# A change to a kernel

A Trainium2 kernel in raw Bass. Each change is traced through the code before it is run; then its result is given, and at the end why.

## The inputs

From the reference program:

~~~python
D_MODEL = 1024
BATCH = 1
SEQ = 256
DEPTH = 2
HEAD_DIM = 64
A_HEADS = D_MODEL // (4 * HEAD_DIM)
A_VDIM = 2 * HEAD_DIM
B_HEADS = D_MODEL // (2 * HEAD_DIM)
C_HEADS = D_MODEL // HEAD_DIM
Q_BLOCK = 128
N_GROUPS = 4
EXPERTS_PER_GROUP = 4
N_EXPERTS = N_GROUPS * EXPERTS_PER_GROUP
TOP_K = 2
D_EXPERT = D_MODEL
MOE_BLOCK = 128
EPS = 1e-6
N_EVEN = (DEPTH + 1) // 2
N_ODD = DEPTH // 2
kernel_name = 'hybrid_diff_stickbreak_fox_hmoe'
_drawn_inputs = setup_inputs
def setup_inputs(seed: int = 0) -> dict:
    key = jax.random.key(seed)
    ks = iter(jax.random.split(key, 32))
    nrm = lambda shape, scale: jax.random.normal(next(ks), shape, jnp.float32) * scale
    gain = lambda shape: 1.0 + nrm(shape, 0.02)
    d = D_MODEL
    return {
        'x': nrm((BATCH, SEQ, d), 1.0),
        'norm_mix_g': gain((DEPTH, d)),
        'norm_ffn_g': gain((DEPTH, d)),
        'ab_w_in': nrm((N_EVEN, d, 3 * d), d ** -0.5),
        'a_q_gain': gain((N_EVEN, HEAD_DIM)),
        'a_k_gain': gain((N_EVEN, HEAD_DIM)),
        'a_lam_q1': nrm((N_EVEN, HEAD_DIM), 0.1),
        'a_lam_k1': nrm((N_EVEN, HEAD_DIM), 0.1),
        'a_lam_q2': nrm((N_EVEN, HEAD_DIM), 0.1),
        'a_lam_k2': nrm((N_EVEN, HEAD_DIM), 0.1),
        'a_subln_g': gain((N_EVEN, A_VDIM)),
        'ab_w_out': nrm((N_EVEN, d, d), d ** -0.5),
        'c_w_in': nrm((N_ODD, d, 3 * d + C_HEADS), d ** -0.5),
        'c_b_f': jax.random.uniform(next(ks), (N_ODD, C_HEADS), jnp.float32, 2.0, 5.0),
        'c_q_gain': gain((N_ODD, HEAD_DIM)),
        'c_k_gain': gain((N_ODD, HEAD_DIM)),
        'c_w_out': nrm((N_ODD, d, d), d ** -0.5),
        'moe_w_group': nrm((DEPTH, d, N_GROUPS), d ** -0.5),
        'moe_b_group': nrm((DEPTH, N_GROUPS), 0.01),
        'moe_w_router': nrm((DEPTH, d, N_EXPERTS), d ** -0.5),
        'moe_b_router': nrm((DEPTH, N_EXPERTS), 0.01),
        'moe_w_gate': nrm((DEPTH, N_EXPERTS, d, D_EXPERT), d ** -0.5),
        'moe_w_up': nrm((DEPTH, N_EXPERTS, d, D_EXPERT), d ** -0.5),
        'moe_w_down': nrm((DEPTH, N_EXPERTS, D_EXPERT, d), D_EXPERT ** -0.5),
    }
def setup_inputs(seed=0):
    import zlib
    import numpy as np
    out = dict(_drawn_inputs(seed))
    spreads = {}
    factors = {'a_lam_k2': 3.506,
     'c_q_gain': 8.0,
     'c_k_gain': 5.213,
     'moe_b_group': 4.358,
     'moe_b_router': 5.781}
    for name, (base, spread) in spreads.items():
        noise = np.random.default_rng([zlib.crc32(name.encode()), seed]).standard_normal(out[name].shape)
        drawn = base * np.exp(spread * noise) if base else spread * noise
        out[name] = __import__('jax').numpy.asarray(drawn.astype(out[name].dtype))
    for name, factor in factors.items():
        out[name] = (out[name] * factor).astype(out[name].dtype)
    return out
~~~

## The kernel

This version passes the check below. Parts that the changes do not touch are left out, as marked.

~~~python
import math
from contextlib import ExitStack
# ... lines 3 to 8 stand in the diff
ACT = mybir.ActivationFunctionType
AX_X = mybir.AxisListType.X
P = 128
D = 1024
T = 256
NT = T // P
NC = D // P
HALF = D // 2
SUB = NC // 2
COLS = 512
UNITS = 6
UNIT = SUB * D
HD = 64
A_HEADS, B_HEADS, C_HEADS = 4, 8, 16
JOBS = 8
N_GROUPS, PER_GROUP = 4, 4
N_EXPERTS = N_GROUPS * PER_GROUP
NR = N_GROUPS + N_EXPERTS
RING = 8
# ... lines 28 to 40 left out
PLAN = [EVEN_UNITS, ODD_UNITS]
class LayerSignals:
    def __init__(self, nc, ctx, layer):
        def sem(name):
            return ctx.enter_context(nc.semaphore(f"{name}_{layer}"))
        self.squares_summed = sem("squares_summed")
        self.rsq_in = sem("rsq_in")
        self.rsq_guess = sem("rsq_guess")
# ... lines 49 to 54 stand in the diff
        self.sumsq_psum = sem("sumsq_psum")
        self.root_done = sem("root_done")
# ... lines 57 to 63 left out
        self.pt_act = sem("pt_act")
        self.o_psum = sem("o_psum")
# ... lines 66 to 79 stand in the diff
        self.xt_ready = sem("xt_ready")
        self.gate_exp = sem("gate_exp")
# ... lines 82 to 93 left out
        self.unit_loaded = [sem(f"unit_loaded{u}") for u in range(RING)]
        self.unit_used = [sem(f"unit_used{u}") for u in range(RING)]
# ... lines 96 to 101 left out
        else:
            self.pt_dve = sem("pt_dve")
            self.forget_psum = sem("forget_psum")
            self.forget_abs = sem("forget_abs")
            self.forget_ln = sem("forget_ln")
            self.cum_ready = sem("cum_ready")
def trunk(nc, x, norm_mix_g, norm_ffn_g, ab_w_in, a_q_gain, a_k_gain, a_lam_q1, a_lam_k1, a_lam_q2,
          a_lam_k2, a_subln_g, ab_w_out, c_w_in, c_b_f, c_q_gain, c_k_gain, c_w_out, moe_w_group,
          moe_b_group, moe_w_router, moe_b_router, moe_w_gate, moe_w_up, moe_w_down, out):
    with ExitStack() as ctx:
        def sb(name, shape, dt=F32):
# ... lines 113 to 124 stand in the diff
        probs = sb("probs", [P, 4, SW])
        pT = sb("pT", [P, 4, SW])
        pT_flat = pT[:, :, :].rearrange("p a b -> p (a b)")
        squares = [pT_flat[:, COLS * i:COLS * (i + 1)] for i in range(2)]
# ... lines 129 to 151 left out
        lam_s = sb("lam_s", [P, 4])
        neg_lam = sb("neg_lam", [P, 1])
        wf3 = sb("wf3", [P, NC, 96])
        b_f = sb("b_f", [96, 1])
# ... lines 156 to 165 left out
        forget = [probs_flat[0:96, T * i:T * (i + 1)] for i in range(5)]
# ... lines 167 to 171 left out
        rt = v_flat[:, 64:64 + 14 * NT * 4].rearrange("p (k t n) -> p k t n", k=14, t=NT)
        picked = v_flat[:, 192:224].rearrange("p (t g e) -> p t g e", t=NT, g=N_GROUPS)
        chosen_f = v_flat[:, 224:256].rearrange("p (t e) -> p t e", t=NT)
        weight_of = v_flat[:, 256:256 + NT * (ROUNDS * N_EXPERTS + 1)].rearrange("p (t e) -> p t e", t=NT)
        chosen_bf = sb("chosen_bf", [P, NT, N_EXPERTS], BF16)
# ... lines 177 to 189 left out
        bank = [ctx.enter_context(nc.psum_tensor(f"bank{i}", [P, COLS], F32)) for i in range(8)]
        ACC, GATE, UP, Y, MISC = bank[0:4], bank[4], bank[5], bank[6], bank[7]
        O_BANK, SUM_BANK = bank[6], bank[7]
# ... lines 193 to 200 left out
        forget_loaded = sem("forget_loaded")
        forget_zeroed = sem("forget_zeroed")
        tables_made = sem("tables_made")
        lam_sums = sem("lam_sums")
# ... lines 205 to 210 stand in the diff
        CONSTS = 16
        GAINS, PARAMS = 16 * 8, 16 * 13
        ROUTER, FORGET, WIN = 16 * 12, 16 * 9, 16 * 2
        w_in = [ab_w_in[0], c_w_in[0]]
        w_out = [ab_w_out[0], c_w_out[0]]
        norm_steps = [sum(2 for k, _ in units if k == "norm") for units in PLAN]
        SUBLN = 4
        def is_b(layer, job):
            return layer == 0 and job >= A_HEADS
# ... lines 220 to 228 stand in the diff
            names = ("mix", "qk", "sub", "ffn") if layer == 0 else ("mix", "qk", "ffn")
            return names.index(which) + 1
        def place(k, u):
            return (UNITS * k + u) % RING, (UNITS * k + u) // RING
        def turns(quad, k):
            return quad * QUAD + k
        def used(s, quad, k, u):
            slot, lap = place(k, u)
# ... lines 237 to 248 left out
        def _(sp):
            for t in range(NT):
                sp.dma_start(x_sb[:, t, :], x[0, t * P:(t + 1) * P, :]).then_inc(x_loaded, 16)
            def load(dst, src, signal):
                sp.dma_start(dst, src).then_inc(signal, 16)
            def load_win(layer, u):
                for h in range(2):
                    sp.dma_start(win_view(u)[:, SUB * h:SUB * (h + 1), :],
# ... lines 257 to 268 stand in the diff
                        load(dst[:, i, SUB * h:SUB * (h + 1)],
                             g[i].rearrange("(h p s) -> h p s", h=2, s=SUB)[h], gains_loaded)
            for u in range(UNITS):
                load_win(0, u)
            for i, (q, k) in enumerate(((a_q_gain, a_k_gain), (c_q_gain, c_k_gain))):
                for j, g in enumerate((q, k)):
                    for m in range(2):
                        load(g_qk[HD * m:HD * (m + 1), i, j:j + 1],
                             g[0].rearrange("(p a) -> p a", a=1), params_loaded)
# ... lines 278 to 284 stand in the diff
                for w, c, n in ((moe_w_group, 0, N_GROUPS), (moe_w_router, N_GROUPS, N_EXPERTS)):
                    for h in range(2):
                        load(w_rt[:, i, SUB * h:SUB * (h + 1), c:c + n], rows(w[i])[h],
                             router_loaded)
            sp.wait_ge(forget_zeroed, 2)
            for g in range(3):
                load(b_f[32 * g:32 * g + C_HEADS, :], c_b_f[0].rearrange("(p a) -> p a", a=1),
                     forget_loaded)
                for h in range(2):
                    load(wf3[:, SUB * h:SUB * (h + 1), 32 * g:32 * g + C_HEADS],
                         rows(c_w_in[0])[h, :, :, 3 * D:3 * D + C_HEADS], forget_loaded)
            for layer in range(LAYERS):
                s = layers[layer]
# ... lines 298 to 305 stand in the diff
                sp.wait_ge(s.slots_ready, 1)
                last_quad = sp.value_load(last_quads[0:1, layer:layer + 1],
                                          min_val=N_EXPERTS // QUAD - 1,
                                          max_val=ROUNDS * N_EXPERTS // QUAD - 1)
                with sp.Fori(0, last_quad) as quad:
                    first = (quad & (N_EXPERTS // QUAD - 1)) * QUAD
                    for i in range(LAPS * RING):
                        k, u = (RING + i) // UNITS, (RING + i) % UNITS
                        sp.wait_ge(s.unit_used[i % RING], quad * LAPS + (i // RING + 1))
# ... lines 315 to 320 left out
                for i in range((LAPS - 1) * RING):
                    k, u = (RING + i) // UNITS, (RING + i) % UNITS
                    sp.wait_ge(s.unit_used[i % RING], last_quad * LAPS + (i // RING + 1))
                    load_unit(layer, i % RING, u, N_EXPERTS - QUAD + k)
                if layer + 1 < LAYERS:
                    for u in range(UNITS):
                        sp.wait_ge(s.unit_used[u], last_quad * LAPS + LAPS)
                        load_win(layer + 1, u)
            for q in range(4):
                sp.wait_ge(layers[-1].moe_out, q + 1)
                t, h = q // 2, q % 2
                sp.dma_start(out[0, t * P:(t + 1) * P, HALF * h:HALF * (h + 1)],
                             x_sb[:, t, HALF * h:HALF * (h + 1)]).then_inc(out_stored, 16)
            sp.wait_ge(out_stored, 64)
        @block.gpsimd
        def _(pool):
            steps = [0]
            def own(ins):
                steps[0] += 1
                ins.then_inc(pool_step, 1)
                pool.wait_ge(pool_step, steps[0])
# ... lines 342 to 385 left out
            for g in range(3):
                part = sel_head[32 * g:32 * (g + 1), :]
# ... lines 388 to 392 left out
        def _(act):
            act.preload_act_table_set("natural_log_exp_and_others")
            steps = [0]
            def own(ins):
                steps[0] += 1
                ins.then_inc(act_step, 1)
                act.wait_ge(act_step, steps[0])
# ... lines 400 to 405 stand in the diff
                act.activation(root_y[0:r, 0:c], root_ln[0:r, 0:c], ACT.Exp, scale=-0.5
                               ).then_inc(s.rsq_guess, 1)
            def slots_free(layer, j):
                s = layers[layer]
# ... lines 410 to 413 left out
            def exponentials(layer, j):
                s = layers[layer]
                for m in range(2):
                    slot = 2 * (j % 2) + m
                    if is_b(layer, j):
# ... lines 419 to 426 left out
                        act.activation(z, z, ACT.Ln, bias=1.0).then_inc(s.b_ln, 1)
# ... lines 428 to 432 left out
                    for i in range(NT):
                        k = 2 * m + i
                        last = act.activation(probs[:, slot, map_cols(i)], b[:, map_cols(i)], ACT.Exp,
                                              bias=nmax[:, j % 2, k:k + 1],
                                              accum_out=rsum[:, j % 2, k:k + 1])
                    last.then_inc(s.exp_done, 1)
            def second(layer, j):
                s = layers[layer]
                if is_b(layer, j):
                    slots_free(layer, j)
                    for m in range(2):
                        slot = 2 * (j % 2) + m
# ... lines 445 to 451 left out
                act.activation(pT[:, 2 * (j % 2), :], bank[0][:, 0:SW], ACT.Copy).then_inc(s.pt_act, 1)
            def output(layer, j):
                s = layers[layer]
                act.wait_ge(s.o_psum, j + 1)
                act.activation(oT[:, j, :], O_BANK[:, 0:T], ACT.Copy).then_inc(s.o_ready, 1)
# ... lines 457 to 460 left out
            for layer in range(LAYERS):
                s = layers[layer]
                for t in range(NT):
                    if layer == 0:
                        act.wait_ge(x_loaded, 16 * NT)
                    else:
# ... lines 467 to 475 stand in the diff
                            act.wait_ge(s.sumsq_psum, done - 1)
                        c = first + 2 * (j % 2)
                        act.activation(squares[done % 2],
# ... lines 479 to 492 stand in the diff
                    if i < JOBS:
# ... lines 494 to 498 left out
                for t in range(NT):
# ... lines 500 to 509 stand in the diff
                                          max_val=ROUNDS * N_EXPERTS // QUAD - 1)
                with act.Fori(0, last_quad + 1) as quad:
                    for k in range(QUAD):
                        act.wait_ge(*used(s, quad, k, 1))
                        act.activation(gate_e, GATE[:, :], ACT.Exp, scale=-1.0).then_inc(s.gate_exp, 1)
                        act.wait_ge(s.giveT_psum, turns(quad, k + 1))
                        act.activation(giveT, GATE[:, 0:T], ACT.Copy).then_inc(s.giveT_ready, 1)
                        act.wait_ge(*used(s, quad, k, 5))
                        act.activation(y_sb, Y[:, :], ACT.Copy).then_inc(s.y_ready, 1)
        @block.vector
        def _(dve):
            steps = [0]
            def own(ins):
                steps[0] += 1
                ins.then_inc(dve_step, 1)
                dve.wait_ge(dve_step, steps[0])
            ts, tt, stt = nc.vector.tensor_scalar, nc.vector.tensor_tensor, nc.vector.scalar_tensor_tensor
            def root(s, n, src, r, c, count):
                xs, ys, tmp = root_x[0:r, 0:c], root_y[0:r, 0:c], root_t[0:r, 0:c]
                ts(xs, src, 1.0 / count, EPS, ALU.mult, ALU.add).then_inc(s.rsq_in, 1)
# ... lines 530 to 533 left out
            def normalise(layer, which, table):
# ... lines 535 to 543 left out
                for g in range(4):
                    t, h = g // 2, g % 2
                    dve.wait_ge(s.ht_psum, 4 * n + g + 1)
                    tt(hT[:, SUB * h:SUB * (h + 1), P * t:P * (t + 1)],
                       bank[2 + g][:, :].rearrange("p (c t) -> p c t", c=SUB),
                       gains(table, layer, h, P), ALU.mult).then_inc(s.ht_ready, 1)
            def make_tables():
# ... lines 551 to 557 left out
                nc.vector.tensor_reduce(lam_s[:, 0:2], lam_prod, AX_X, ALU.add).then_inc(lam_sums, 1)
# ... lines 559 to 562 left out
                dve.wait_ge(lam_exp, 1)
                own(tt(neg_lam[:, :], lam_s[:, 3:4], lam_s[:, 2:3], ALU.subtract))
                own(ts(neg_lam[:, :], neg_lam[:, :], -LAM_INIT, None, ALU.add))
            def first(layer, j):
# ... lines 567 to 569 left out
                for m in range(2):
                    slot = 2 * (j % 2) + m
# ... lines 572 to 578 left out
            def second(layer, j):
                s = layers[layer]
                slot = 2 * (j % 2)
# ... lines 582 to 610 left out
            def third(layer, j):
                s = layers[layer]
                if layer == 0:
                    return
                dve.wait_ge(s.t_psum, maps_before(layer, j) + 2)
# ... lines 616 to 626 stand in the diff
                own(nc.vector.tensor_tensor_scan(z, ones_bf[0:96, 0:1].to_broadcast([96, T]), lf, 0.0,
                                                 ALU.mult, ALU.add))
                own(nc.vector.tensor_copy(cum[0][:, :], z))
                own(tt(z, z, cum[0][:, :], ALU.subtract))
                own(nc.vector.tensor_copy(cum[1][:, :], z))
                own(tt(z, z, cum[1][:, :], ALU.subtract))
                own(nc.vector.tensor_copy(cum[2][:, :], z))
                for g in range(3):
                    r = slice(32 * g, 32 * (g + 1))
                    nc.vector.tensor_copy(cum_pos[r, :], cum[g][r, :])
                    last = ts(cum_neg[r, :], cum[g][r, :], -1.0, None, ALU.mult)
                last.then_inc(s.cum_ready, 1)
            def first_of(row_max, values, out_ap):
                own(tt(rt[:, 3], values, spread(row_max, [P, NT, 4]), ALU.is_equal))
                d = desc4[:, :].rearrange("p (a k) -> p a k", a=1).to_broadcast([P, NT, 4])
                own(tt(rt[:, 4], rt[:, 3], d, ALU.mult))
                own(nc.vector.tensor_reduce(rt[:, 5, :, 0:1], rt[:, 4], AX_X, ALU.max))
                own(tt(out_ap, d, spread(rt[:, 5, :, 0:1], [P, NT, 4]), ALU.is_equal))
# ... lines 645 to 658 stand in the diff
                for t in range(NT):
                    last = tt(picked[:, t], experts[:, t], in_group[:, t], ALU.mult)
                own(last)
                own(reduce(rt[:, 7], picked[:, :, :, :].rearrange("p t g e -> p t e g"), AX_X, ALU.add))
                own(reduce(rt[:, 8, :, 0:1], rt[:, 7], AX_X, ALU.max))
                first_of(rt[:, 8, :, 0:1], rt[:, 7], rt[:, 9])
                own(stt(rt[:, 10], rt[:, 9], NEG, rt[:, 7], ALU.mult, ALU.add))
# ... lines 666 to 675 stand in the diff
                own(tt(rt[:, 3], rt[:, 9], spread(rt[:, 13, :, 2:3], [P, NT, 4]), ALU.mult))
                own(tt(rt[:, 4], rt[:, 11], spread(rt[:, 13, :, 3:4], [P, NT, 4]), ALU.mult))
                own(tt(rt[:, 3], rt[:, 3], rt[:, 4], ALU.add))
                own(tt(rt[:, 4], rt[:, 9], rt[:, 11], ALU.add))
                for t in range(NT):
                    def over_groups(value):
                        return value[:, t:t + 1, :].to_broadcast([P, N_GROUPS, PER_GROUP])
                    tt(chosen_f[:, t].rearrange("p (g e) -> p g e", g=N_GROUPS), in_group[:, t],
                       over_groups(rt[:, 4]), ALU.mult)
# ... lines 685 to 696 stand in the diff
                for r in range(ROUNDS):
                    last = ts(slot_of[:, :, N_EXPERTS * r:N_EXPERTS * (r + 1)],
# ... lines 699 to 706 left out
            own(nc.vector.memset(wf3[:, :, :], 0.0))
            nc.vector.memset(b_f[:, :], 0.0).then_inc(forget_zeroed, 1)
            nc.vector.memset(slot_of[:, :, ROUNDS * N_EXPERTS:], -1.0).then_inc(forget_zeroed, 1)
# ... lines 710 to 719 stand in the diff
                    else:
                        c = at + 2 * (j % 2)
                        dst = qkT[:, c:c + 2, :].rearrange("p a b -> p (a b)")
                    if kind == "scaled":
                        ts(dst, bank[j % 2][:, :], SCALE, None, ALU.mult).then_inc(s.proj_out, 1)
                    else:
                        nc.vector.tensor_copy(dst, bank[j % 2][:, :]).then_inc(s.proj_out, 1)
                    if j == norm_steps[layer]:
                        dve.wait_ge(s.sumsq_psum, norm_steps[layer])
# ... lines 729 to 733 left out
                    if j >= first_spread:
                        for g in range(applied, min(spreads, applied + 4)):
                            dve.wait_ge(s.root_spread, g + 1)
                            is_k = 1 if 2 * g >= spreads else 0
                            q2 = qkT[:, 2 * g:2 * g + 2, :].rearrange("p a b -> p (a b)")
# ... lines 739 to 746 stand in the diff
                        root(s, roots_before(layer, "sub"), SUM_BANK[0:32, 0:T], 32, T, P
                             ).then_inc(s.root_done, 1)
# ... lines 749 to 762 left out
                for q in range(4):
                    dve.wait_ge(s.out_psum, q + 1)
                    xq = x_sb[:, q // 2, HALF * (q % 2):HALF * (q % 2 + 1)]
                    tt(xq, bank[2 + q][:, :], xq, ALU.add).then_inc(s.x_mixed, 1)
# ... lines 767 to 795 left out
                with dve.Fori(0, last_quad + 1) as quad:
                    for k in range(QUAD):
                        make_take(turns(quad, k + 1))
                        dve.wait_ge(s.gate_exp, turns(quad, k + 1))
                        ts(sig, gate_e, 1.0, None, ALU.add).then_inc(s.gate_plus, 1)
# ... lines 801 to 803 left out
                        tt(sig, GATE[:, :], sig, ALU.mult).then_inc(s.gate_act, 1)
                        dve.wait_ge(s.gate_act, turns(quad, k + 1))
                        dve.wait_ge(*used(s, quad, k, 3))
                        tt(hid, UP[:, :], sig, ALU.mult).then_inc(s.hid_ready, 1)
# ... lines 808 to 819 left out
        def _(pe):
            mm = nc.tensor.matmul
            def tokens_across(s, n):
                for g in range(4):
# ... lines 824 to 828 left out
                    last.then_inc(s.ht_psum, 1)
            def scores(layer, j):
# ... lines 831 to 838 left out
                if is_b(layer, j):
# ... lines 840 to 843 left out
                    for m in range(2):
                        r = slice(HD * m, HD * (m + 1))
                        mm(banks[m][:, T:SW], qkT[r, ck, P:T], qkT[r, cq, P:T], start=False,
                           stop=False, skip_group_check=True).then_inc(s.scores_psum, 1)
                    return
                for m in range(2):
                    if layer == 0:
                        mm(banks[m][:, 0:SW], ident_bf[:, :], bias_a[:, j, :], start=True, stop=False,
                           skip_group_check=True)
                        continue
                    mm(banks[m][:, 0:SW], ident_bf[:, :], mask_causal[:, :], start=True, stop=False,
                       skip_group_check=True)
                    head = sel_head[:, 2 * j + m:2 * j + m + 1]
                    for i in range(NT):
# ... lines 858 to 860 left out
                        mm(banks[m][:, map_cols(i)], cum_pos[:, P * i:P * (i + 1)],
                           head.to_broadcast([96, keys]), start=False, stop=False,
                           skip_group_check=True)
                for i in range(NT):
                    for m in range(2):
                        r = slice(HD * m, HD * (m + 1))
                        last = mm(banks[m][:, map_cols(i)], qkT[r, cq, P * i:P * (i + 1)],
                                  qkT[r, ck, 0:P * (i + 1)], start=False, stop=(i == NT - 1),
                                  skip_group_check=True)
                        if i == NT - 1:
                            last.then_inc(s.scores_psum, 1)
            def across(layer, j):
                s = layers[layer]
                n = maps_before(layer, j)
                for m in range(maps_before(layer, j + 1) - n):
                    slot = 2 * (j % 2) + m
                    pe.wait_ge(s.p_ready, n + m + 1)
                    if is_b(layer, j):
                        b, soft = bank[2 + slot], pT[:, slot, :]
                        mm(b[:, 0:SW], neg_from[:, :], soft, start=False, stop=False,
                           skip_group_check=True)
                        mm(b[:, P:T], neg_ones[:, :], soft[:, T:SW], start=False, stop=False,
                           skip_group_check=True)
                        mm(b[:, 0:SW], ident_bf[:, :], mask_strict[:, :], start=False, stop=True,
                           skip_group_check=True).then_inc(s.t_psum, 1)
# ... lines 886 to 892 left out
            def weighted_values(layer, j):
# ... lines 894 to 903 left out
                slot = 2 * (j % 2)
                if layer == 0 and j < A_HEADS:
                    heads = [(slice(0, P), P * j, P)]
                else:
                    at = HALF + P * (j - A_HEADS) if layer == 0 else P * j
# ... lines 909 to 920 left out
            for layer in range(LAYERS):
# ... lines 922 to 927 stand in the diff
                        if g >= 4:
# ... lines 929 to 935 left out
                        last.then_inc(s.root_spread, 1)
# ... lines 937 to 959 stand in the diff
                        for half in range(2):
                            c = 2 * (j - 1) + half
                            last = mm(SUM_BANK[0:32, 0:T], slide[:, 30 - 2 * c:62 - 2 * c],
# ... lines 963 to 965 left out
                    if j >= STEPS - 2:
                        if j == STEPS - 2:
                            pe.wait_ge(s.root_done, 1)
                        upto = min(normed, spreads + 4)
# ... lines 970 to 980 stand in the diff
                pe.wait_ge(s.root_applied, normed)
# ... lines 982 to 991 left out
                if layer == 0:
                    pe.wait_ge(s.root_done, 2)
                    for g in range(2):
                        for c in range(2):
                            h = 2 * g + c
                            last = mm(bank[g][:, T * c:T * (c + 1)],
                                      ident[0:32, h:h + 1].to_broadcast([32, P]), root_y[0:32, :],
# ... lines 999 to 1012 stand in the diff
                pe.wait_ge(s.ht_ready, 8)
                if layer == 0:
                    pe.wait_ge(router_loaded, ROUTER)
                for i in range(NT):
# ... lines 1017 to 1035 stand in the diff
                        k = c % SUB
                        for t in range(NT):
                            last = mm(b[:, P * k:P * (k + 1)], by_chunk(t, c // SUB, k),
                                      take[:, t, :], start=(t == 0), stop=(t == NT - 1))
                    last.then_inc(s.gathered, 1)
                def two_halves(b, left, quad, turn, units):
                    for h, u in enumerate(units):
                        slot, lap = place(turn, u)
                        pe.wait_ge(s.unit_loaded[slot], quad * (LAPS * 16)
# ... lines 1045 to 1050 left out
                        last.then_inc(s.unit_used[slot], 1)
# ... lines 1052 to 1057 left out
                with pe.Fori(0, last_quad + 1) as quad:
                    for k in range(QUAD):
# ... lines 1060 to 1074 left out
                        for c in range(SUB):
                            part = hid.rearrange("p (q s) -> p s q", s=SUB)[:, c, :]
# ... lines 1077 to 1083 left out
                        for t in range(NT):
                            for half in range(2):
                                r = slice(SLOTS * half, SLOTS * (half + 1))
                                last = mm(ACC[2 * t + half][:, :], giveT[r, P * t:P * (t + 1)],
                                          y_sb[r, :], start=False, stop=False,
                                          skip_group_check=True)
# ... lines 1090 to 1094 left out
def kernel(**inputs):
# ... lines 1096 to 1100 left out
    for name in INPUTS:
        a = np.ascontiguousarray(inputs[name])
        arrays[f"in_{name}"] = a
        args.append(nc.dram_tensor(f"in_{name}", a.shape, mybir.dt.from_np(a.dtype),
                                   kind="ExternalInput").ap())
    args.append(nc.dram_tensor("out_0", (1, T, D), F32, kind="ExternalOutput").ap())
# ... lines 1107 to 1109 left out
~~~

## The check

Each version is built for the chip and then run in the instruction-level simulator with its race detector on. The run must end, and the outputs must be finite and agree with the reference within bounds. A version can fail by a data race, a semaphore race, a deadlock, NaN or inf, wrong values, a read of memory that it has not written, or a refusal by the build. The simulator fills memory that was never written with NaN and refuses most reads of bytes that still belong to an earlier tile.

## Change 1, to the kernel above

~~~diff
--- before.py
+++ after.py
@@ -3,6 +3,7 @@
 import concourse.bass as bass
 from concourse import mybir
 F32 = mybir.dt.float32
+F32R = mybir.dt.float32r
 BF16 = mybir.dt.bfloat16
 I32 = mybir.dt.int32
 ALU = mybir.AluOpType
@@ -49,6 +50,10 @@
         self.hn_ready = sem("hn_ready")
         self.ht_psum = sem("ht_psum")
         self.ht_ready = sem("ht_ready")
+        self.h_high = sem("h_high")
+        self.h_low = sem("h_low")
+        self.w_high = sem("w_high")
+        self.w_low = sem("w_low")
         self.proj_psum = sem("proj_psum")
         self.proj_out = sem("proj_out")
         self.squared = sem("squared")
@@ -66,14 +71,6 @@
         self.o_ready = sem("o_ready")
         self.out_psum = sem("out_psum")
         self.x_mixed = sem("x_mixed")
-        self.logits_psum = sem("logits_psum")
-        self.logits_ready = sem("logits_ready")
-        self.rt_shift = sem("rt_shift")
-        self.rt_exp = sem("rt_exp")
-        self.rt_gap = sem("rt_gap")
-        self.rt_gap_exp = sem("rt_gap_exp")
-        self.chosen = sem("chosen")
-        self.rank_psum = sem("rank_psum")
         self.slots_ready = sem("slots_ready")
         self.take_ready = sem("take_ready")
         self.gathered = sem("gathered")
@@ -113,12 +110,23 @@
             return ctx.enter_context(nc.sbuf_tensor(name, shape, dt))
         def sem(name):
             return ctx.enter_context(nc.semaphore(name))
-        ring = sb("ring", [P, RING, UNIT])
-        w_out_sb = ring[:, UNITS:RING, :].rearrange("p u (c n) -> p (u c) n", n=D)
+        def rounded(name, shape, at):
+            return nc.alloc_sbuf_tensor_at(name, shape, F32R, offset=at)
+        ring, ring_at = [], []
+        for slot in range(RING):
+            ring.append(sb(f"ring{slot}", [P, UNIT]))
+            ring_at.append(nc.sbuf_base - 4 * UNIT)
         x_sb = sb("x_sb", [P, NT, D])
         hn = sb("hn", [P, NT, D])
         oT = hn[:, :, :].rearrange("p a (b t) -> p (a b) t", t=T)
+        hn_at = nc.sbuf_base - 4 * NT * D
         hT = sb("hT", [P, NC, T])
+        hT_at = nc.sbuf_base - 4 * NC * T
+        h_high = rounded("h_high", [P, NC, T], hn_at)
+        h_low = rounded("h_low", [P, NC, T], hT_at)
+        w_low = [rounded(f"w_low{u}", [P, NC, COLS], ring_at[u]) for u in range(UNITS)]
+        w_high = [rounded(f"w_high{i}", [P, NC, COLS], ring_at[UNITS + i])
+                  for i in range(RING - UNITS)]
         o_squares = hT[:, 0:A_HEADS, :]
         qkT = sb("qkT", [P, 16, T])
         v_sb = sb("v_sb", [P, NT, D])
@@ -205,6 +213,13 @@
         lam_exp = sem("lam_exp")
         out_stored = sem("out_stored")
         wout_loaded = sem("wout_loaded")
+        logits_psum = sem("logits_psum")
+        rt_shift = sem("rt_shift")
+        rt_exp = sem("rt_exp")
+        rt_gap = sem("rt_gap")
+        rt_gap_exp = sem("rt_gap_exp")
+        chosen = sem("chosen")
+        rank_psum = sem("rank_psum")
         layers = []
         for i in range(LAYERS):
             layers.append(LayerSignals(nc, ctx, i))
@@ -220,9 +235,11 @@
         def rows(w):
             return w.rearrange("(h p s) n -> h p s n", h=2, s=SUB)
         def win_view(u):
-            return ring[:, u, :].rearrange("p (c n) -> p c n", c=NC)
+            return ring[u][:, :].rearrange("p (c n) -> p c n", c=NC)
+        def wout_view(h):
+            return ring[UNITS + h][:, :].rearrange("p (c n) -> p c n", n=D)
         def expert_rhs(u, s, half):
-            return ring[:, u, s * D + HALF * half:s * D + HALF * (half + 1)]
+            return ring[u][:, s * D + HALF * half:s * D + HALF * (half + 1)]
         def maps_before(layer, job):
             return job + max(0, job - A_HEADS) if layer == 0 else 2 * job
         def roots_before(layer, which):
@@ -257,12 +274,14 @@
                                  rows(w_in[layer])[h, :, :, COLS * u:COLS * (u + 1)]
                                  ).then_inc(layers[layer].unit_loaded[u], 16)
             def load_wout(layer):
-                sp.dma_start(w_out_sb[:, :, :], w_out[layer].rearrange("(c p) n -> p c n", p=P)
-                             ).then_inc(wout_loaded, 16)
+                for h in range(2):
+                    sp.dma_start(wout_view(h), w_out[layer].rearrange("(h c p) n -> h p c n", h=2,
+                                                                      p=P)[h]
+                                 ).then_inc(wout_loaded, 16)
             def load_unit(layer, slot, u, e):
                 w = (moe_w_gate, moe_w_up, moe_w_down)[u // 2][layer]
                 src = w[bass.ds(e, 1)].rearrange("e (h p s) n -> (e h) p (s n)", h=2, s=SUB)[u % 2]
-                sp.dma_start(ring[:, slot, :], src).then_inc(layers[layer].unit_loaded[slot], 16)
+                sp.dma_start(ring[slot][:, :], src).then_inc(layers[layer].unit_loaded[slot], 16)
             for i in range(LAYERS):
                 for g, dst in ((norm_mix_g, gain_mix), (norm_ffn_g, gain_ffn)):
                     for h in range(2):
@@ -278,7 +297,6 @@
             load(g_sub[:, :], a_subln_g[0].rearrange("(p a) -> p a", a=1), params_loaded)
             for j, g in enumerate((a_lam_q1, a_lam_k1, a_lam_q2, a_lam_k2)):
                 load(lam_in[:, j, :], g[0].partition_broadcast(P), params_loaded)
-            load_wout(0)
             for i in range(LAYERS):
                 load(b_rt[:, i, 0:N_GROUPS], moe_b_group[i].partition_broadcast(P), router_loaded)
                 load(b_rt[:, i, N_GROUPS:NR], moe_b_router[i].partition_broadcast(P), router_loaded)
@@ -298,8 +316,7 @@
                 for u in range(UNITS):
                     sp.wait_ge(s.proj_psum, 2 * u + 2)
                     load_unit(layer, u, u, 0)
-                if layer > 0:
-                    load_wout(layer)
+                load_wout(layer)
                 sp.wait_ge(s.out_psum, 4)
                 for slot in range(UNITS, RING):
                     load_unit(layer, slot, slot - UNITS, 1)
@@ -400,6 +417,14 @@
             def sum_squares(s, t):
                 act.activation(qk_flat[:, D * t:D * (t + 1)], x_sb[:, t, :], ACT.Square,
                                accum_out=ssq[:, t:t + 1]).then_inc(s.squares_summed, 1)
+            def weights_high(s, u):
+                act.wait_ge(s.unit_loaded[u], WIN)
+                if u >= 2:
+                    act.wait_ge(s.proj_psum, 2 * (u - 1))
+                for h in range(2):
+                    part = slice(SUB * h, SUB * (h + 1))
+                    act.activation(w_high[u % 2][:, part, :], win_view(u)[:, part, :],
+                                   ACT.Copy).then_inc(s.w_high, 1)
             def root_guess(s, n, r, c):
                 act.wait_ge(s.rsq_in, n)
                 own(act.activation(root_ln[0:r, 0:c], root_x[0:r, 0:c], ACT.Ln))
@@ -467,9 +492,23 @@
                         act.wait_ge(layers[layer - 1].moe_out, 4)
                     sum_squares(s, t)
                 root_guess(s, roots_before(layer, "mix"), P, NT)
+                weights_high(s, 0)
+                act.wait_ge(s.ht_psum, 4)
+                act.wait_ge(s.ht_ready, 4)
+                for h in range(2):
+                    part = slice(SUB * h, SUB * (h + 1))
+                    act.activation(h_high[:, part, :], hT[:, part, :], ACT.Copy
+                                   ).then_inc(s.h_high, 1)
                 done = 0
                 for j in range(STEPS):
                     kind, first = PLAN[layer][j // 2]
+                    if j % 2 == 0 and j // 2 + 1 < UNITS:
+                        weights_high(s, j // 2 + 1)
+                    if j == 0 and layer == 1:
+                        act.wait_ge(s.forget_abs, 1)
+                        own(act.activation(forget[2], forget[1], ACT.Exp, scale=-1.0))
+                        act.activation(forget[3], forget[2], ACT.Ln, bias=1.0
+                                       ).then_inc(s.forget_ln, 1)
                     if kind == "norm":
                         act.wait_ge(s.proj_out, j + 1)
                         if done >= 2:
@@ -479,14 +518,11 @@
                                        qkT[:, c:c + 2, :].rearrange("p a b -> p (a b)"), ACT.Square
                                        ).then_inc(s.squared, 1)
                         done += 1
-                root_guess(s, roots_before(layer, "qk"), 32, T)
-                if layer == 0:
-                    act.wait_ge(lam_sums, 1)
-                    act.activation(lam_s[:, 2:4], lam_s[:, 0:2], ACT.Exp).then_inc(lam_exp, 1)
-                if layer == 1:
-                    act.wait_ge(s.forget_abs, 1)
-                    own(act.activation(forget[2], forget[1], ACT.Exp, scale=-1.0))
-                    act.activation(forget[3], forget[2], ACT.Ln, bias=1.0).then_inc(s.forget_ln, 1)
+                    if j == norm_steps[layer]:
+                        root_guess(s, roots_before(layer, "qk"), 32, T)
+                        if layer == 0:
+                            act.wait_ge(lam_sums, 1)
+                            act.activation(lam_s[:, 2:4], lam_s[:, 0:2], ACT.Exp).then_inc(lam_exp, 1)
                 for i in range(JOBS + 2):
                     if layer == 0 and i == SUBLN + 3:
                         root_guess(s, roots_before(layer, "sub"), 32, T)
@@ -500,10 +536,10 @@
                     act.wait_ge(s.x_mixed, 2 * (t + 1))
                     sum_squares(s, t)
                 root_guess(s, roots_before(layer, "ffn"), P, NT)
-                act.wait_ge(s.rt_shift, 1)
-                act.activation(rt[:, 2], rt[:, 1], ACT.Exp).then_inc(s.rt_exp, 1)
-                act.wait_ge(s.rt_gap, 1)
-                act.activation(rt[:, 12, :, 1:2], rt[:, 12, :, 0:1], ACT.Exp).then_inc(s.rt_gap_exp, 1)
+                act.wait_ge(rt_shift, layer + 1)
+                act.activation(rt[:, 2], rt[:, 1], ACT.Exp).then_inc(rt_exp, 1)
+                act.wait_ge(rt_gap, layer + 1)
+                act.activation(rt[:, 12, :, 1:2], rt[:, 12, :, 0:1], ACT.Exp).then_inc(rt_gap_exp, 1)
                 act.wait_ge(s.slots_ready, 1)
                 last_quad = act.value_load(last_quads[0:1, layer:layer + 1],
                                           min_val=N_EXPERTS // QUAD - 1,
@@ -616,11 +652,17 @@
                 if j >= 2:
                     dve.wait_ge(s.o_psum, j - 1)
                 nc.vector.tensor_copy(pT[:, 2 * (j % 2) + 1, :], bank[1][:, 0:SW]).then_inc(s.pt_dve, 1)
+            def weights_low(s, u):
+                for h in range(2):
+                    part = slice(SUB * h, SUB * (h + 1))
+                    dve.wait_ge(s.w_high, 2 * u + h + 1)
+                    tt(w_low[u][:, part, :], win_view(u)[:, part, :],
+                       w_high[u % 2][:, part, :].bitcast(F32), ALU.subtract).then_inc(s.w_low, 1)
             def forget_gate(s):
                 z, az, _, ln1, lf = forget
                 dve.wait_ge(s.forget_psum, 1)
                 dve.wait_ge(forget_loaded, FORGET)
-                own(ts(z, SUM_BANK[0:96, 0:T], b_f[:, :], None, ALU.add))
+                own(ts(z, O_BANK[0:96, 0:T], b_f[:, :], None, ALU.add))
                 stt(az, z, -1.0, z, ALU.mult, ALU.max).then_inc(s.forget_abs, 1)
                 dve.wait_ge(s.forget_ln, 1)
                 own(stt(lf, z, 0.0, ln1, ALU.min, ALU.subtract))
@@ -645,14 +687,14 @@
             def route(layer):
                 s = layers[layer]
                 reduce = nc.vector.tensor_reduce
-                dve.wait_ge(s.logits_psum, 1)
+                dve.wait_ge(logits_psum, layer + 1)
                 own(tt(lg[:, :, :], MISC[:, 0:NT * NR].rearrange("p (t n) -> p t n", t=NT),
                        b_rt[:, layer:layer + 1, :].to_broadcast([P, NT, NR]), ALU.add))
                 groups = lg[:, :, 0:N_GROUPS]
                 experts = lg[:, :, N_GROUPS:NR].rearrange("p t (g e) -> p t g e", g=N_GROUPS)
                 own(reduce(rt[:, 0, :, 0:1], groups, AX_X, ALU.max))
                 tt(rt[:, 1], groups, spread(rt[:, 0, :, 0:1], [P, NT, 4]), ALU.subtract
-                   ).then_inc(s.rt_shift, 1)
+                   ).then_inc(rt_shift, 1)
                 first_of(rt[:, 0, :, 0:1], groups, rt[:, 6])
                 in_group = rt[:, 6].rearrange("p t (g a) -> p t g a", a=1).to_broadcast(
                     [P, NT, N_GROUPS, PER_GROUP])
@@ -666,10 +708,10 @@
                 own(reduce(rt[:, 8, :, 1:2], rt[:, 10], AX_X, ALU.max))
                 first_of(rt[:, 8, :, 1:2], rt[:, 10], rt[:, 11])
                 tt(rt[:, 12, :, 0:1], rt[:, 8, :, 1:2], rt[:, 8, :, 0:1], ALU.subtract
-                   ).then_inc(s.rt_gap, 1)
-                dve.wait_ge(s.rt_exp, 1)
+                   ).then_inc(rt_gap, 1)
+                dve.wait_ge(rt_exp, layer + 1)
                 own(reduce(rt[:, 13, :, 0:1], rt[:, 2], AX_X, ALU.add))
-                dve.wait_ge(s.rt_gap_exp, 1)
+                dve.wait_ge(rt_gap_exp, layer + 1)
                 own(stt(rt[:, 13, :, 1:2], rt[:, 12, :, 1:2], 1.0, rt[:, 13, :, 0:1], ALU.add, ALU.mult))
                 own(nc.vector.reciprocal(rt[:, 13, :, 2:3], rt[:, 13, :, 1:2]))
                 own(tt(rt[:, 13, :, 3:4], rt[:, 13, :, 2:3], rt[:, 12, :, 1:2], ALU.mult))
@@ -685,12 +727,12 @@
                     last = tt(weight_of[:, t, 0:N_EXPERTS].rearrange("p (g e) -> p g e", g=N_GROUPS),
                               in_group[:, t], over_groups(rt[:, 3]), ALU.mult)
                 own(last)
-                nc.vector.tensor_copy(chosen_bf[:, :, :], chosen_f[:, :, :]).then_inc(s.chosen, 1)
+                nc.vector.tensor_copy(chosen_bf[:, :, :], chosen_f[:, :, :]).then_inc(chosen, 1)
                 for r in range(1, ROUNDS):
                     nc.vector.tensor_copy(weight_of[:, :, N_EXPERTS * r:N_EXPERTS * (r + 1)],
                                           weight_of[:, :, 0:N_EXPERTS])
                 nc.vector.tensor_copy(weight_of[:, :, ROUNDS * N_EXPERTS:], weight_of[:, :, 0:1])
-                dve.wait_ge(s.rank_psum, 1)
+                dve.wait_ge(rank_psum, layer + 1)
                 own(stt(picked[:, :, :, :].rearrange("p t g e -> p t (g e)"),
                         Y[:, 0:NT * N_EXPERTS].rearrange("p (t e) -> p t e", t=NT), 1.0,
                         chosen_f[:, :, :], ALU.add, ALU.mult))
@@ -710,10 +752,22 @@
             for layer in range(LAYERS):
                 s = layers[layer]
                 normalise(layer, "mix", gain_mix)
+                weights_low(s, 0)
+                if layer == 1:
+                    dve.wait_ge(s.forget_psum, 1)
+                for h in range(2):
+                    part = slice(SUB * h, SUB * (h + 1))
+                    dve.wait_ge(s.h_high, h + 1)
+                    tt(h_low[:, part, :], hT[:, part, :], h_high[:, part, :].bitcast(F32),
+                       ALU.subtract).then_inc(s.h_low, 1)
+                if layer == 1:
+                    forget_gate(s)
                 spreads = norm_steps[layer]
                 applied = 0
                 for j in range(STEPS):
                     kind, at = PLAN[layer][j // 2]
+                    if j % 2 == 0 and j // 2 + 1 < UNITS:
+                        weights_low(s, j // 2 + 1)
                     dve.wait_ge(s.proj_psum, j + 1)
                     if kind == "v":
                         dst = v_sb[:, j % 2, at:at + COLS]
@@ -739,8 +793,6 @@
                             stt(q2, q2, g_qk[:, layer, is_k:is_k + 1], bank[2 + g % 4][:, :],
                                 ALU.mult, ALU.mult).then_inc(s.root_applied, 1)
                             applied = g + 1
-                if layer == 1:
-                    forget_gate(s)
                 for i in range(JOBS + 2):
                     if layer == 0 and i == SUBLN + 3:
                         dve.wait_ge(s.o_sumsq, SUBLN)
@@ -922,6 +974,12 @@
                 s = layers[layer]
                 tokens_across(s, 0)
                 pe.wait_ge(s.ht_ready, 4)
+                if layer == 1:
+                    pe.wait_ge(forget_loaded, FORGET)
+                    for c in range(NC):
+                        last = mm(O_BANK[0:96, 0:T], wf3[:, c, :], hT[:, c, :], start=(c == 0),
+                                  stop=(c == NC - 1))
+                    last.then_inc(s.forget_psum, 1)
                 normed, spreads = norm_steps[layer], 0
                 def spread_roots(g0, g1):
                     for g in range(g0, g1):
@@ -937,23 +995,29 @@
                 for j in range(STEPS):
                     kind, at = PLAN[layer][j // 2]
                     u = j // 2
-                    if j % 2 == 0:
-                        pe.wait_ge(s.unit_loaded[u], WIN)
                     if j >= 2:
                         pe.wait_ge(s.proj_out, j - 1)
-                    w = win_view(u)
-                    if kind == "v":
-                        t = j % 2
-                        for c in range(NC):
-                            last = mm(bank[j % 2][:, :], hT[:, c, P * t:P * (t + 1)], w[:, c, :],
-                                      start=(c == 0), stop=(c == NC - 1))
-                    else:
-                        for half in range(2):
-                            col = P * (2 * (j % 2) + half)
+                    high, low = w_high[u % 2], w_low[u]
+                    pe.wait_ge(s.w_high, 2 * u + 2)
+                    pe.wait_ge(s.h_high, 2)
+                    for n, (w, x_part) in enumerate(((high, h_high), (low, h_high), (high, h_low))):
+                        if n == 1:
+                            pe.wait_ge(s.w_low, 2 * u + 2)
+                        if n == 2:
+                            pe.wait_ge(s.h_low, 2)
+                        for half in range(1 if kind == "v" else 2):
                             for c in range(NC):
+                                if kind == "v":
+                                    t = j % 2
+                                    last = mm(bank[j % 2][:, :], x_part[:, c, P * t:P * (t + 1)],
+                                              w[:, c, :], start=(n == 0 and c == 0),
+                                              stop=(n == 2 and c == NC - 1))
+                                    continue
+                                col = P * (2 * (j % 2) + half)
                                 last = mm(bank[j % 2][:, T * half:T * (half + 1)],
-                                          w[:, c, col:col + P], hT[:, c, :], start=(c == 0),
-                                          stop=(c == NC - 1))
+                                          w[:, c, col:col + P], x_part[:, c, :],
+                                          start=(n == 0 and half == 0 and c == 0),
+                                          stop=(n == 2 and c == NC - 1), skip_group_check=True)
                     last.then_inc(s.proj_psum, 1)
                     if 1 <= j <= normed:
                         pe.wait_ge(s.squared, j)
@@ -970,11 +1034,6 @@
                         spread_roots(spreads, upto)
                         spreads = upto
                 if layer == 1:
-                    pe.wait_ge(forget_loaded, FORGET)
-                    for c in range(NC):
-                        last = mm(SUM_BANK[0:96, 0:T], wf3[:, c, :], hT[:, c, :], start=(c == 0),
-                                  stop=(c == NC - 1))
-                    last.then_inc(s.forget_psum, 1)
                     pe.wait_ge(s.cum_ready, 1)
                 else:
                     pe.wait_ge(tables_made, A_HEADS)
@@ -999,14 +1058,14 @@
                                       start=True, stop=True)
                         last.then_inc(s.sub_spread, 1)
                     pe.wait_ge(s.sub_applied, 2)
-                pe.wait_ge(wout_loaded, 16 * (layer + 1))
+                pe.wait_ge(wout_loaded, 32 * (layer + 1))
                 pe.wait_ge(s.o_ready, JOBS)
                 pe.wait_ge(s.exp_done, 2 * JOBS)
                 for q in range(4):
                     t, h = q // 2, q % 2
                     for c in range(NC):
                         last = mm(bank[2 + q][:, :], oT[:, c, P * t:P * (t + 1)],
-                                  w_out_sb[:, c, HALF * h:HALF * (h + 1)], start=(c == 0),
+                                  wout_view(c // SUB)[:, c % SUB, HALF * h:HALF * (h + 1)], start=(c == 0),
                                   stop=(c == NC - 1))
                     last.then_inc(s.out_psum, 1)
                 tokens_across(s, 1)
@@ -1017,19 +1076,19 @@
                     for c in range(NC):
                         last = mm(MISC[:, NR * i:NR * (i + 1)], hT[:, c, P * i:P * (i + 1)],
                                   w_rt[:, layer, c, :], start=(c == 0), stop=(c == NC - 1))
-                last.then_inc(s.logits_psum, 1)
+                last.then_inc(logits_psum, 1)
                 for q in range(4):
                     last = mm(ACC[q][:, :], ident[:, :],
                               x_sb[:, q // 2, HALF * (q % 2):HALF * (q % 2 + 1)], start=True,
                               stop=False, skip_group_check=True)
-                pe.wait_ge(s.chosen, 1)
+                pe.wait_ge(chosen, layer + 1)
                 ranks = [(0, [(before_bf, 0)]), (1, [(ones_bf, 0), (before_bf, 1)]),
                          (2, [(ones_bf, 0), (ones_bf, 1)])]
                 for k, terms in ranks:
                     for n, (w, t) in enumerate(terms):
                         last = mm(Y[:, N_EXPERTS * k:N_EXPERTS * (k + 1)], w[:, :], chosen_bf[:, t, :],
                                   start=(n == 0), stop=(n == len(terms) - 1))
-                last.then_inc(s.rank_psum, 1)
+                last.then_inc(rank_psum, 1)
                 def gather():
                     for c in range(NC):
                         b = MISC if c < SUB else Y
~~~

### Trace

1. The diff, hunk by hunk.
   - `F32R` is named.
   - Per layer, `h_high`, `h_low`, `w_high` and `w_low` semaphores appear. Eight routing semaphores go, and seven return once per kernel; `logits_ready` does not.
   - `ring` becomes eight [P, 4096] tensors. `h_high` lies on `hn`, `h_low` on `hT`, `w_low[u]` on slots 0–5, `w_high[0..1]` on slots 6–7.
   - `win_view`, `wout_view`, `expert_rhs` and `load_unit` follow the split. `load_wout` becomes two DMAs, issued after the projections in both layers.
   - ACT gains `weights_high` and the `h_high` copies. The "qk" `root_guess`, lambda Exp and forget Exp/Ln move into its step loop.
   - DVE gains `weights_low` and `h_low`; `forget_gate` moves ahead of its step loop and reads `O_BANK`.
   - PE runs three products per projection, and the forget matmul moves before them into bank 6.
   - The routing semaphores are awaited at `layer + 1`; `wout_loaded` at `32 * (layer + 1)`.

2. Sizes and counts. A slot is 4096 × 4 = 16 KiB per partition, and [P, 8, 512] F32R is also 16 KiB. `hn` and `hT` are 8 KiB, as are `h_high` and `h_low`. The ring is still 128 KiB, so no space is added. Each offset is taken just after its own allocation, for a ring slot `nc.sbuf_base - 4 * UNIT`, the start if that base counts bytes upward. Semaphores change by +8 −16 +7 = −1.

3. Is `w_low[u]` written over weights still being read? ACT waits `unit_loaded[u]` at 32, copies each half, and increments `w_high`. DVE waits `2 * u + h + 1`, then subtracts in place, element on element. For u=0 half 0 it needs 1, for u=5 half 1 it needs 12. ACT has finished reading that half, and the wait carries the DMA completion to DVE. PE waits `w_low` at 2u+2 before the second product. SP refills slot u only after `proj_psum` 2u+2. That closes slots 0–5.

4. The two `w_high` buffers. For u=2 ACT waits `proj_psum` 2, the end of steps 0 and 1; for u=5 it waits 8, the end of unit 3. PE reached those counts only after `w_low` of that unit, so DVE's reads of the old `w_high` are finished too. W_out used to be loaded into slots 6–7 early in layer 0; the new `load_wout` follows the loop whose last wait is `proj_psum` 12. In layer 1, ACT first waits for layer 0's `moe_out` 4, behind the expert matmuls.

5. Does `h_high` overwrite `hn` before its transposes end? ACT waits `ht_psum` 4, and `ht_ready` 4 for its source. DVE's `h_low` waits for the matching `h_high`, which also returns DVE's own `hT` completion to it; the Trainium skill's VectorE page warns that its drain alone does not make such a read safe. In layer 1 the forget matmuls read full `hT`; DVE waits `forget_psum` 1 before overwriting. `oT` reuses `hn` only after `o_psum`, issued by PE after all projections.

6. PSUM flags. For q/k, half 0 at n=0, c=0 starts; half 1 has start False throughout. Would half 1 add stale data? The Trainium skill's PSUM page says a first matmul clears the bits of the whole 2 KiB bank over the quadrants it writes. All 128 partitions are written, so half 1's columns 256–511 are clear and its first pass overwrites. Halves run in sequence, and nothing else starts in that bank before the step ends. V uses one start at n=0, c=0. Both matmul operands are F32R in every product, with 256 or 512 output columns; only low × low is dropped.

7. Can the step loop lock? At j=0 ACT prepares unit 1 and DVE subtracts it; PE step 0 needs only unit 0 and the hidden halves, already prepared. At j=2 ACT waits `proj_psum` 2 for unit 2, and PE steps 0–1 do not need unit 2. Layer 1's last preparation is j=8, u=5, needing count 8. At step 8 PE waits `squared` 8, issued by ACT at j=7. DVE then waits `sumsq_psum` 8, and ACT's moved `root_guess` at j=8 answers DVE's root. In layer 0, with the four norm steps first that the `j <= normed` waits imply, the same happens at j=4, ahead of unit 4's preparation at j=6.

8. The lambda Exp is now inside that loop: can `lam_sums` arrive only after it? The call to `make_tables` is not printed. The code between the DVE step loop and the job loop is visible and has no call. A call before the layers would have stopped the old version, whose ACT answered after the projections. A call in the left-out lines by `norm_steps` fits, and there DVE answers after its root. No cycle follows from the printed lines.

9. Forget gate. PE writes bank 6 after `ht_ready` 4 in layer 1, past layer 0's last ACT read of `Y`. DVE increments `forget_abs`, and ACT answers at j=0 after `weights_high(1)`, which has no `proj_psum` wait. ACT then proceeds to its first norm wait. `forget` occupies `probs` columns 0–1279, while `squares` lies in `pT`, so earlier timing does not mix them. `cum`'s allocation is left out; it is indexed `cum[0][:, :]` like a tensor. PE reuses bank 6 for attention after `cum_ready`.

10. W_out and shared semaphores. Slot 6 holds chunks 0–3, slot 7 chunks 4–7, matching `c // SUB`, `c % SUB`. Two 16-increments give 32, then 64, and PE waits for both. `load_unit` into slots 6–7 still waits `out_psum` 4. Each routing semaphore's second increment follows the first's wait: `rt_exp` answers `rt_shift`, `rank_psum` answers `chosen`, and so on. ACT's `unit_loaded` wait reaches SP's later increments through `w_high`, PE and `proj_psum`.

11. No fault was found. The riskiest new access is DVE's in-place `h_low` over `hT` in layer 1 while PE may read it; `dve.wait_ge(s.forget_psum, 1)` closes it. What remains uncertain is the builder's handling of aliased F32R tensors and the left-out allocations. The forecast is a pass.

Verdict before the run: it passes the check (chance of passing: 77 in 100).

### Result

The version passed the check.

## Why change 1 passed

A near version deadlocked:

~~~text
DeadlockException: Deadlock detected!
simulate(): machine quiescent with 20 timeline(s) still parked — deadlock:
  core 0 I-1208: parked on SemWait { wait: SyncWait { sync_type: semaphore, id: 124, ant_name: Some("rsq_guess_0"), wait_mode: sem_ge_imm, wait_value: Some(2), wait_reg: None }, receive_overhead_ns: 7 }
  core 0 I-126: parked on SemWait { wait: SyncWait { sync_type: semaphore, id: 132, ant_name: Some("proj_psum_0"), wait_mode: sem_ge_imm, wait_value: Some(8), wait_reg: None }, receive_overhead_ns: 0 }
[cut]
~~~

From that version to this one:

~~~diff
--- before.py
+++ after.py
@@ -519,8 +519,9 @@
                                        ).then_inc(s.squared, 1)
                         done += 1
-                root_guess(s, roots_before(layer, "qk"), 32, T)
-                if layer == 0:
-                    act.wait_ge(lam_sums, 1)
-                    act.activation(lam_s[:, 2:4], lam_s[:, 0:2], ACT.Exp).then_inc(lam_exp, 1)
+                    if j == norm_steps[layer]:
+                        root_guess(s, roots_before(layer, "qk"), 32, T)
+                        if layer == 0:
+                            act.wait_ge(lam_sums, 1)
+                            act.activation(lam_s[:, 2:4], lam_s[:, 0:2], ACT.Exp).then_inc(lam_exp, 1)
                 for i in range(JOBS + 2):
                     if layer == 0 and i == SUBLN + 3:
~~~

The delicate place is the circle between ACT, DVE and PE inside layer 0's projection loop. ACT's `weights_high(s, 5)`, called at j=8, waits for `proj_psum` 8. DVE, at `if j == norm_steps[layer]:` (j=4), reaches the "qk" root, which needs ACT's `rsq_guess` at 2.

In the near version ACT answered only after its whole step loop. DVE had then raised `proj_out` to 5 before parking. PE's `pe.wait_ge(s.proj_out, j - 1)` lets step 6 run (it needs 5) but stops step 7 (it needs 6). So `proj_psum` stays at 7, one short of 8.

The message matches: `rsq_guess_0` is awaited at 2 and `proj_psum_0` at 8. It names no engine; SP's `sp.wait_ge(s.proj_psum, 2 * u + 2)` at u=3 also needs 8, so that entry may be SP's or ACT's; by the code both stop at that count.

The line that keeps this version right is ACT's own `if j == norm_steps[layer]:`. It calls `root_guess` at j=4, after `weights_high(s, 3)`, which needs only count 4, and before `weights_high(s, 4)` at j=6. The deciding rule, from the code, is that each engine issues its instructions in order, so an answer placed behind a wait that depends on it never comes.

The trace in hindsight. The forecast was right. Step 7 decided it: it places ACT's answer at j=4 in layer 0, ahead of unit 4's preparation at j=6, which is the order the near version lacked. It did not count PE's stop at `proj_psum` 7. The root's wait stands in left-out lines; the message's `rsq_guess_0` at 2 confirms it. Step 8 guessed where `make_tables` is called, and step 9 left `cum`'s allocation open. The pass settles, for the build and the simulator, that the call placement does not lock and that step 11's aliased F32R tensors are accepted; the chip was not run.

To carry over. When a new per-step wait is put into one engine's unrolled loop, find each answer that engine owes inside its partner's loop and count how far the semaphore can rise without it. An answer left after the loop can hold that count one short of the new wait.
